# A change to a kernel

A Trainium2 kernel in raw Bass. Each change is traced through the code before it is run; then its result is given, and at the end why.

## The inputs

From the reference program:

~~~python
D_MODEL = 1024
BATCH = 1
SEQ = 512
DEPTH = 2
DEC_BATCH = 8
DEC_SEQ = 8
PAST_LEN = 1024
PAGE_SIZE = 128
N_A_LAYERS = DEPTH // 2
N_B_LAYERS = DEPTH - N_A_LAYERS
D_RNN = D_MODEL
N_LRU_BLOCKS = 8
LRU_BLOCK = D_RNN // N_LRU_BLOCKS
CONV_WIDTH = 4
LRU_C = 8.0
N_HEADS = 8
HEAD_DIM = D_MODEL // (2 * N_HEADS)
V_DIM = 2 * HEAD_DIM
D_FF = 2816
ROPE_THETA = 10000.0
Q_BLOCK = 128
NORM_EPS = 1e-6
N_ADA = 9
kernel_name = "yoco_hawk_diff_attn_macaron_adaln"
~~~

The reference program's inputs, by name, type and shape:

~~~text
x_prompt: float32 [1, 512, 1024]
x_sample: float32 [8, 8, 1024]
c_prompt: float32 [1, 1024]
c_sample: float32 [8, 1024]
state_conv: float32 [1, 8, 3, 1024]
state_h: float32 [1, 8, 1024]
cache_k: float32 [80, 128, 8, 2, 64]
cache_v: float32 [80, 128, 8, 128]
page_table: int32 [8, 8]
ada_w: float32 [2, 1024, 9216]
ada_b: float32 [2, 9216]
norm_g: float32 [2, 3, 1024]
ffn_w_gu: float32 [2, 2, 1024, 5632]
ffn_w_d: float32 [2, 2, 2816, 1024]
a_w_in: float32 [1, 1024, 2048]
a_conv_w: float32 [1, 4, 1024]
a_conv_b: float32 [1, 1024]
a_w_rg: float32 [1, 8, 128, 128]
a_b_rg: float32 [1, 1024]
a_w_ig: float32 [1, 8, 128, 128]
a_b_ig: float32 [1, 1024]
a_lambda: float32 [1, 1024]
a_w_out: float32 [1, 1024, 1024]
kv_ada_w: float32 [1024, 2048]
kv_ada_b: float32 [2048]
kv_norm_g: float32 [1024]
w_kv: float32 [1024, 2048]
b_w_q: float32 [1, 1024, 1024]
b_lambda: float32 [1, 4, 64]
b_subln_g: float32 [1, 128]
b_w_o: float32 [1, 1024, 1024]
final_g: float32 [1024]
~~~

## The kernel

This version passes the check below. Parts that the changes do not touch are left out, as marked.

~~~python
from contextlib import ExitStack
import math
import numpy as np
import concourse.bass as bass
from concourse import mybir
F32 = mybir.dt.float32
F32R = mybir.dt.float32r
I32 = mybir.dt.int32
ALU = mybir.AluOpType
ACT = mybir.ActivationFunctionType
AXX = mybir.AxisListType.X
P = 128
D_MODEL = 1024
SEQ = 512
# ... lines 15 to 18 left out
N_HEADS = 8
HEAD_DIM = 64
# ... lines 21 to 30 left out
T = SEQ + S_TOK
TH = T // 2
PB = SEQ - TH
# ... lines 34 to 82 left out
CREDITS = {"k_out0": 16, "k_out1": 16, "v_out0": 16, "v_out1": 16, "w_done": 2, "w_lo": 2, "s0_free": 2,
           "s1_free": 2,
           "res_tmp": 1, "h_lo": 2,
           "rg_conv": NCV, "rg_scan": 2 * NSC, "rg_gate": NGA, "gates_done": 2, "rope_done": 2, "v_turned": 1,
           "v_ready": 2, "p_ready": 1, "att_ready": 2, "tp_done": 1, "attT_ready": 1, "pv_done": 8, "o_evac": 1,
           "nmx_ready": 1, "kg_done": 2, "ss_full": 1, "sp_ready": 1, "c_ready": 1, "at_done": 1,
           "at_ready": 1, "pvs_done": 1, "os_picked": 1, "os_evac": 1}
def trunk(nc, consts, xT, page_table, ada_w, w_gu, w_d4, w_d6, w_in, w_gate, w_out, w_kv, w_q, w_o, k_cache, v_cache,
# ... lines 91 to 104 left out
    def ffn(layer, which):
# ... lines 106 to 110 left out
        for c, tiles in enumerate(CHUNKS):
# ... lines 112 to 116 left out
            down(src=src, k=tiles, sums=(c == len(CHUNKS) - 1), gate=(tile0 + 8 * chunk0 + 16, 0.5) if c == 0 else None,
                 last=(layer == 1 and which == 1 and c == 3), narrow=True, then_fast=(c < 3), turn_b=(c == 0))
# ... lines 119 to 154 left out
    with ExitStack() as ctx:
# ... lines 156 to 238 left out
        R = region
# ... lines 240 to 251 left out
        oT, ks, vs = R["oT"], R["ks"], R["vs"]
        kh, vh = [R["kh0"], R["kh1"]], [R["vh0"], R["vh1"]]
        q_swapped, q_a, q_b = R["q_swapped"], R["q_a"], R["q_b"]
# ... lines 255 to 260 left out
        ps = ctx.enter_context(nc.psum_tensor("ps", [P, 8, 512], F32))
# ... lines 262 to 292 left out
        def c(name, a=0, b=None):
            at, n = CONST[name]
            return cst[:, at + a:at + (n if b is None else b)]
# ... lines 296 to 301 left out
        sems = {}
# ... lines 303 to 333 left out
        def _(sp):
# ... lines 335 to 341 left out
            def ada_loads(g, half):
# ... lines 343 to 358 left out
                if ADA_ORDER[n][0] in FIRSTS:
                    first = ADA_ORDER[n][0]
                    before = next(s for s in plan if s["kind"] == "norm" and s["u"] == first)
                    if first not in LATE_FIRST and first != 96:
                        sp.wait_ge(sems["w_done"], before["u"] - 4 + CREDITS["w_done"])
# ... lines 364 to 389 left out
            def v_load(b, p):
                page = page_of(b, p, v_cache)
                if b and not (b == 1 and p >= 4):
                    sp.wait_ge(sems["v_used"], N_PAGES * (b - 1) + p + 1)
                to = (vr if b else first_vr)[p]
                sp.dma_start(to[:, :], v_cache[bass.ds(page, 1)].rearrange("o p n -> p (o n)"))\
                    .then_inc(sems[f"v_full{p}"], 16)
            def head_load(h):
# ... lines 398 to 400 left out
                sp.dma_start(kh[j][:, :], kT_out[h, :, 0:SEQ]).then_inc(sems[f"kh_full{j}"], 16)
                sp.dma_start(vh[j][:, :, :], v_prompt[h]).then_inc(sems[f"vh_full{j}"], 16)
            for s in plan:
                u0 = s["u"]
                if s["units"]:
                    for i in range(s.get("loaded", 0) // 2, s["units"] // 2):
                        for j in range(2):
                            unit_load(s["src"], s["row"] + 2 * i + j, u0 + 2 * i + j, j)
                            if s["kind"] == "q" and (i, j) == (1, 0):
                                sp.wait_ge(sems["pt_in"], 16)
                                sp.wait_ge(sems["ada_done"], N_MOD_TILES // 8 - 1)
                                sp.wait_ge(sems["w_done"], u0 + CREDITS["w_done"])
# ... lines 413 to 417 left out
                                sp.dma_start(ks[:, :, :], kT_out[:, :, SEQ:T].rearrange("h p s -> p h s"))\
                                    .then_inc(sems["s_small"], 16)
                                sp.dma_start(vs[:, :, :], v_sample.rearrange("h s e -> s h e"))\
                                    .then_inc(sems["s_small"], 16)
                            if s["kind"] == "rglru":
                                sp.wait_ge(sems["gates_done"], 2 * i + j - 1 + CREDITS["gates_done"])
                                sp.dma_start(gw[j], w_gate[2 * i + j]).then_inc(sems[f"gw_full{j}"], 16)
                if s["kind"] == "q":
# ... lines 426 to 437 stand in the diff
                        v_load(1, p)
                    for g in range(2):
                        k_load(1, g)
                    for n in range(DEC_BATCH):
# ... lines 442 to 447 left out
                        if n + 1 < DEC_BATCH:
                            for p in range(N_PAGES if n else 4):
                                v_load(n + 1, p)
# ... lines 451 to 461 left out
        def _(pe):
            credit(pe, "os_picked", "w_done", "gates_done", "v_turned", "tp_done", "pv_done", "kg_done",
# ... lines 464 to 513 left out
            def first_unit(u, j, norm, sums):
                pe.wait_ge(sems["w_lo"], splits(u) + 1 + CREDITS["w_lo"])
                pe.wait_ge(sems["s0_free"], u + CREDITS["s0_free"])
                pe.wait_ge(sems["s1_free"], u + CREDITS["s1_free"])
                ada_burst(FIRSTS[u])
                last_sums(sums, 1)
                for n in range(2):
                    if n == 1:
                        pe.wait_ge(sems["norm_s"], norm + 1)
                    for k in range(KT):
                        pe.wait_ge(sems["norm_lo"], 16 * norm + 8 * n + k + 1)
                        end = n == 1 and k == KT - 1
                        for t in range(2):
                            mm = part(j, t, n, k, plain_at, KT)
                            if end:
                                mm.then_inc(sems["w_done" if t else "out0_full"], 1)
                ada_turn(FIRSTS[u])
            def first_pair(u, norm, sums, between=None):
# ... lines 532 to 536 left out
                pe.wait_ge(sems["s1_free"], u + CREDITS["s1_free"])
                if sums:
                    last_sums(sums, 1)
                for n in range(2):
                    for m in range(2):
# ... lines 542 to 552 left out
                        for k in range(KT):
                            if m == 0:
                                pe.wait_ge(sems["norm_lo"], 16 * norm + 8 * n + k + 1)
                            for t in range(2):
                                mm = part(m, t, n, k, rhs, KT, bank=m)
                                if k == KT - 1 and n == 1:
                                    mm.then_inc(sems["w_done" if t else "out0_full"], 1)
# ... lines 560 to 567 left out
            def fast_unit(u, f, first):
                def product(i, fresh=False):
                    out = ps[:, (2 if u % 2 else 0) if PRODUCT_BANK[i] is None else PRODUCT_BANK[i], 0:TH]
                    whi, wlo = operand(w_hi, i, u), operand(w_lo, i, u)
                    for k in range(4):
                        high, low = bx[:, PRODUCT_B[i] + k, 0:TH], bx[:, PRODUCT_B[i] + k, TH:T]
                        cols = slice(P * k, P * k + P)
# ... lines 575 to 586 left out
                else:
                    pe.wait_ge(sems["s1_free"], u - 1 + CREDITS["s1_free"])
# ... lines 589 to 591 left out
                    pe.wait_ge(sems["s1_free"], u + CREDITS["s1_free"])
# ... lines 593 to 611 left out
                product(6).then_inc(sems["w_done"], 1)
# ... lines 613 to 617 left out
                pe.wait_ge(sems["s1_free"], u + CREDITS["s1_free"])
# ... lines 619 to 623 left out
                    mm.then_inc(sems["w_done" if n else "half_full"], 1)
# ... lines 625 to 628 left out
                pe.wait_ge(sems["s1_free"], u + CREDITS["s1_free"])
# ... lines 630 to 635 left out
                            mm.then_inc(sems["w_done" if t else "out0_full"], 1)
# ... lines 637 to 666 left out
                pe.wait_ge(sems["s1_free"], u + CREDITS["s1_free"])
                tile_products(j, 1, rhs, 1, k_tiles, None, 0, "w_done", freed)
# ... lines 669 to 679 left out
                pe.wait_ge(sems["s1_free"], u + 1 + CREDITS["s1_free"])
# ... lines 681 to 693 left out
            for s in plan:
# ... lines 695 to 715 left out
                if s["kind"] in ("up", "kv", "q"):
                    after_kv = s["kind"] == "up" and s["rope"] == N_HEADS and s["row"] == 0
                    for m in range(s["units"]):
# ... lines 719 to 724 left out
                        elif s["kind"] == "kv" and m == KT - 1:
                            pe.wait_ge(sems["w_lo"], splits(u) + 1 + CREDITS["w_lo"])
                            pe.wait_ge(sems["s0_free"], u + CREDITS["s0_free"])
                            pe.wait_ge(sems["s1_free"], u + CREDITS["s1_free"])
                            for k in range(KT):
# ... lines 730 to 734 left out
                                mm.then_inc(sems["w_done" if k == KT - 1 else "hh_free"], 1)
# ... lines 736 to 757 left out
                if s["kind"] == "attention":
# ... lines 759 to 836 left out
                    def scores_ahead(t):
                        n, i = t // 4, t % 4
                        if i == 0:
                            pe.wait_ge(sems[f"kh_full{n % 2}"], 16 * (n // 2) + 16)
                        scores(i, n % 2, t)
# ... lines 842 to 846 left out
                    def round_(n, j, more):
                        for i in range(4):
                            t = 4 * n + i
                            if t + 1 < 4 * N_HEADS:
                                scores_ahead(t + 1)
# ... lines 852 to 861 left out
                                sample_turn(n)
                                if more:
                                    page_scores(n + 1, 1)
                            if i >= 2:
                                page_outputs(n, i - 2)
# ... lines 867 to 878 stand in the diff
                    head_sums(N_HEADS - 1)
                    pe.wait_ge(sems["ss_sq"], 1)
                    pe.matmul(ps[:, 4, :], ones, sq_s.rearrange("p h s -> p (h s)"), start=True, stop=True)\
                        .then_inc(sems["ss_sum"], 1)
        @block.scalar
        def _(act):
            credit(act, "rg_gate", "p_ready", "attT_ready", "sp_ready", "at_ready")
            def split_unit(u, j):
                act.wait_ge(sems[f"raw_full{j}"], 16 * (u[0] + 1))
                act.wait_ge(sems["w_done"], u[1] - 1 + CREDITS["w_done"])
                n = width[u[1]]
                act.activation(w_hi[j][:, :, :].rearrange("p k n -> p (k n)")[:, 0:n], raw[j][:, 0:n], ACT.Copy)\
# ... lines 891 to 893 left out
            def high_a11(u, f, first):
                act.wait_ge(sems[f"raw_full{u % 2}"], 16 * (u // 2 + 1))
                if first:
                    act.wait_ge(sems["w_done"], u - 1 + CREDITS["w_done"])
                else:
                    used(f - 1, 1)
                act.activation(operand(w_hi, 0).rearrange("p (k c) -> p k c", c=P), quarter(u % 2, 0, 0), ACT.Copy)\
                   .then_inc(sems["fh_a11"], 1)
            def high_s12(u, f, first):
# ... lines 903 to 905 left out
                act.activation(operands(w_hi, 1), s12, ACT.Copy).then_inc(sems["fh_s12"], 1)
            def high_a12(u, f, first):
                if not first:
                    used(f - 1, 4)
                act.activation(operand(w_hi, 3).rearrange("p (k c) -> p k c", c=P), quarter(u % 2, 0, 1), ACT.Copy)\
                   .then_inc(sems["fh_a12"], 1)
            def high_s34(u, f, first):
                act.wait_ge(sems["f_sum"], 4 * f + 4)
                if first:
                    act.wait_ge(sems["w_done"], u + CREDITS["w_done"])
                else:
                    act.wait_ge(sems["out0_full"], u)
                high = act.activation(operands(w_hi, 4).rearrange("p (a k c) -> p a k c", a=2, c=P), s34_of(u % 2),
                                      ACT.Copy)
                high.then_inc(sems["fh_s34"], 1)
            def high_a22(u, f, first):
                act.wait_ge(sems["w_done"], u - (0 if first else 1) + CREDITS["w_done"])
                act.activation(operand(w_hi, 6, u).rearrange("p (k c) -> p k c", c=P), quarter(u % 2, 1, 1), ACT.Copy)\
                   .then_inc(sems["fh_a22"], 1)
            def turned_hi(n, name):
                act.wait_ge(sems["t_sum"], n)
                row = TURNED[name]
                act.activation(four(bx, row, False), four(bxf, row, True), ACT.Copy).then_inc(sems["t_hi"], 1)
            def split_half(u, j, half):
                if half == 0:
                    act.wait_ge(sems[f"raw_full{j}"], 16 * (u // 2 + 1))
                    act.wait_ge(sems["w_done"], u - 1 + CREDITS["w_done"])
                part = slice(4 * half, 4 * half + 4)
                cols = slice(4 * 256 * half, 4 * 256 * half + 4 * 256)
# ... lines 935 to 947 left out
            def ada_rows(g):
                act.wait_ge(sems["ada_done"], g + 1)
                act.activation(ada_row[g % 2], ps[:, 4 + g % 2, 0:256], ACT.Copy).then_inc(sems["ada_rows"], 1)
# ... lines 951 to 953 left out
            def square_half(st, n):
                act.wait_ge(sems["sq_sum"], 8 * st + KT - 1)
                cols = slice(TH * n, TH * n + TH)
                act.activation(sg[1][:, cols], x[:, KT - 1, cols], ACT.Square).then_inc(sems["sq_last"], 1)
            def statistics(st, n):
                act.wait_ge(sems["sums_full"], 2 * st + n + 1)
                cols = rstd[:, TH * n:TH * n + TH]
# ... lines 961 to 963 left out
                act.activation(cols, cols, ACT.Exp, scale=-0.5).then_inc(sems["rstd_ready"], 1)
            def norm_hi(s, n, k):
                i = 8 * n + k
                wide = PB if n else TH
# ... lines 968 to 971 left out
            def norm_whole(s, n, k):
                i = 8 * n + k
                wide = PB if n else TH
                act.activation(bxf[:, (20 if n else 8) + k, TH:TH + wide], ring[i % 4][:, 0:wide], ACT.Identity,
                               bias=mods[:, s["sh"] + k, 0:1]).then_inc(sems["norm_bf"], 1)
            def norm_first(s, sums, freed):
                act.wait_ge(sems["ada_evac"], s["sh"] // 8 + 1)
                for k in range(KT):
                    if freed and k < KT - 1:
                        act.wait_ge(sems["hh_free"], k + 1)
                    elif freed:
                        act.wait_ge(sems["w_done"], s["u"] + CREDITS["w_done"])
# ... lines 984 to 999 left out
            def pair_hi(u, m, n):
                if n == 0:
                    act.wait_ge(sems["pair_prod"], 2 * ups[u] + m + 1)
                else:
                    act.wait_ge(sems["s1_free"], u + m + 1 + CREDITS["s1_free"])
                act.activation(hn_hi[:, m, TH * n:TH * n + TH], sg[1 - n][:, TH * m:TH * m + TH], ACT.Copy)\
                   .then_inc(sems["h_hi" if n else "pair_hi"], 1)
            def pair_rope(u, m, n):
                kv = u == u_kv
                for t in range(1 if kv else 2):
# ... lines 1010 to 1012 left out
                    else:
                        act.wait_ge(sems["w_done" if t else "out0_full"], count("w_done" if t else "out0_full", u + m + 1))
                        act.wait_ge(sems["pair_rope"], (m if kv else 2 + 2 * m + t) + 1)
                    to, part = (swapped, m) if kv else ((q_swapped, q_a)[m], t)
                    for q in range(4):
                        cp = act.activation(to[32 * q:32 * q + 32, TH * part:TH * part + TH],
                                            ps[32 * (q ^ 1):32 * (q ^ 1) + 32, 2 * t + m, 0:TH], ACT.Copy)
                    cp.then_inc(sems["rope_swap" if n else "pair_swap"], 1)
                if kv:
                    if n == 1:
                        act.wait_ge(sems["w_done"], u + m + 1 + CREDITS["w_done"])
                    act.activation(vraw[m][:, TH * n:TH * n + TH], ps[:, 2 + m, 0:TH], ACT.Copy)\
                       .then_inc(sems["s1_free" if n else "pair_v"], 1)
# ... lines 1026 to 1057 left out
            for at, s in enumerate(plan):
# ... lines 1059 to 1097 left out
                            act.wait_ge(sems["s1_free"], u - 1 + CREDITS["s1_free"])
# ... lines 1099 to 1101 left out
                            act.wait_ge(sems["s1_free"], u + 1 + CREDITS["s1_free"])
                            act.activation(hn_hi[:, 2 * i + j, :], hf[j][:, :], ACT.Copy).then_inc(sems["h_hi"], 1)
                if s["kind"] == "fast":
                    def fast_high(m):
                        act.wait_ge(sems["s1_free"], u0 + m + 1 + CREDITS["s1_free"])
# ... lines 1107 to 1109 left out
                    for m in range(s["units"]):
                        u, f, more = u0 + m, s["fast"] + m, m + 1 < s["units"]
                        bank = 2 if u % 2 else 0
# ... lines 1113 to 1117 left out
                        act.activation(ps[:, 1, 0:TH], ps[:, bank, 0:TH], ACT.Copy).then_inc(sems["f_seed"], 1)
# ... lines 1119 to 1123 left out
                        act.wait_ge(sems["s1_free"], u + CREDITS["s1_free"])
                        act.activation(p5, ps[:, 3, 0:TH], ACT.Copy).then_inc(sems["f_p5"], 1)
# ... lines 1126 to 1139 left out
                if s["kind"] == "down":
                    if "loaded" in s:
                        act.wait_ge(sems["v_used"], N_PAGES * DEC_BATCH)
                    def squares(u, k):
                        act.wait_ge(sems["s0_free"], u + 1 + CREDITS["s0_free"])
                        square(s["stat"], k)
                        if k < KT - 2:
                            act.wait_ge(sems["s1_free"], u + 1 + CREDITS["s1_free"])
                            square(s["stat"], k + 1)
                    for m in range(s["units"]):
# ... lines 1150 to 1156 left out
                        if s.get("turn_b") and m < 2:
                            if m == 0:
                                act.wait_ge(sems["w_done"], u0 + CREDITS["w_done"])
# ... lines 1160 to 1166 left out
                    if s["sums"]:
# ... lines 1168 to 1170 left out
                        act.wait_ge(sems["s1_free"], u0 + s["units"] + CREDITS["s1_free"])
# ... lines 1172 to 1174 left out
                if s["kind"] == "rglru":
# ... lines 1176 to 1183 left out
                    def square_y(n):
                        u = u0 + n
                        act.wait_ge(sems["w_done"], u + 1 + CREDITS["w_done"])
                        act.wait_ge(sems["s1_free"], u + CREDITS["s1_free"])
# ... lines 1188 to 1211 left out
                    def product_hi(n, j):
                        act.wait_ge(sems["rg_scan"], NSC * n + SC["z_sample"] + CREDITS["rg_scan"])
                        act.activation(h_hi[:, n, :], hf[j][:, :], ACT.Copy).then_inc(sems["h_hi"], 1)
# ... lines 1215 to 1239 left out
                if s["kind"] in ("kv", "q"):
# ... lines 1241 to 1248 left out
                    if kv:
                        for j in range(2):
                            act.wait_ge(sems["rope_done"], j + 1 + CREDITS["rope_done"])
# ... lines 1252 to 1254 left out
                    for i in range(1, s["units"] // 2):
                        for j in range(2):
# ... lines 1257 to 1259 left out
                            if kv and 2 * i + j == KT - 1:
                                norm_first(plan[at + 1], 0, True)
                            for t in range(1 if kv else 2):
                                r = s["rope"] + (2 * i + j if kv else 4 * i + 2 * j + t)
# ... lines 1264 to 1269 stand in the diff
                                                        ps[32 * (q ^ 1):32 * (q ^ 1) + 32, 2 * t:2 * t + 2, 0:TH],
                                                        ACT.Copy)
                                cp.then_inc(sems["rope_swap"], 1)
                            if kv:
                                act.wait_ge(sems["w_done"], u + 1 + CREDITS["w_done"])
                                act.wait_ge(sems["v_turned"], 2 * i + j - 1 + CREDITS["v_turned"])
                                act.activation(halves(vraw[j][:, :]), slot(1), ACT.Copy).then_inc(sems["s1_free"], 1)
                            if kv:
                                act.wait_ge(sems["rope_done"], s["rope"] + 2 * i + j + 1 + CREDITS["rope_done"])
# ... lines 1279 to 1282 left out
                if s["kind"] == "attention":
# ... lines 1284 to 1291 left out
                    def turned(i, t):
# ... lines 1293 to 1295 left out
                        act.activation(attT[:, 0:n], ps[:, 6, 0:n], ACT.Copy).then_inc(sems["attT_ready"], 1)
                    def sample_exp(b):
                        act.wait_ge(sems["snmx"], b + 1)
                        act.wait_ge(sems["at_done"], b + CREDITS["at_done"])
                        act.activation(probs[:, 0:PAST_LEN], page_sc, ACT.Exp, bias=nmxs, accum_out=sumss2[:, 0:1])
                        act.activation(probs[:, PAST_LEN:PAST_LEN + S_TOK], new_sc, ACT.Exp, bias=nmxs,
                                       accum_out=sumss2[:, 1:2]).then_inc(sems["sp_ready"], 1)
                    def sample_turned(b):
                        act.wait_ge(sems["at_done"], b + 1 + CREDITS["at_done"])
                        act.wait_ge(sems["pvs_done"], b + CREDITS["pvs_done"])
                        act.activation(aT[:, 0:512], ps[:, 3, :], ACT.Copy)
                        act.activation(aT[0:S_TOK, 512:512 + S_TOK], ps[0:S_TOK, 2, 0:S_TOK], ACT.Copy)\
                           .then_inc(sems["at_ready"], 1)
                    def sample_rows(b):
                        act.wait_ge(sems["pvs_done"], b + 1 + CREDITS["pvs_done"])
                        act.wait_ge(sems["os_picked"], b + CREDITS["os_picked"])
                        act.activation(o_rows, ps[:, 2, 0:256], ACT.Copy).then_inc(sems["os_rows"], 1)
                    def head_square(h):
                        act.wait_ge(sems["o_evac"], h + 1 + CREDITS["o_evac"])
                        act.wait_ge(sems["so_sum"], h)
                        act.activation(o_sq, oT[:, h, 0:SEQ], ACT.Square).then_inc(sems["so_sq"], 1)
                    def head_gain(h):
                        act.wait_ge(sems["so_sum"], h + 1)
                        act.wait_ge(sems["so_n"], h)
                        act.activation(o_rs, ps[:, 1, :], ACT.Ln, scale=1.0 / P, bias=eps_o)\
                           .then_inc(sems["so_ln"], 1)
                        act.wait_ge(sems["so_ln"], h + 1)
                        act.activation(o_rs, o_rs, ACT.Exp, scale=-0.5).then_inc(sems["so_rs"], 1)
                    def head_hi(h):
                        act.wait_ge(sems["kg_done"], 2 * DEC_BATCH + CREDITS["kg_done"])
                        act.wait_ge(sems["so_n"], h + 1)
                        act.activation(h_hi[:, h, 0:SEQ], oT[:, h, 0:SEQ], ACT.Copy).then_inc(sems["h_hi"], 1)
# ... lines 1328 to 1333 stand in the diff
                            if i == 0 and n:
                                sample_rows(n - 1)
                                head_square(n - 1)
                            if i == 1:
                                if n:
                                    head_gain(n - 1)
                                sample_turned(n)
                            if i == 2 and n == 3:
                                split_unit((u0 // 2, u0), 0)
                            if not more:
# ... lines 1344 to 1350 stand in the diff
                    head_square(N_HEADS - 1)
                    head_gain(N_HEADS - 1)
                    act.wait_ge(sems["ss_sum"], 1)
                    act.activation(rs_s.rearrange("p h s -> p (h s)"), ps[:, 4, :], ACT.Ln, scale=1.0 / P, bias=eps_o)\
                       .then_inc(sems["ss_ln"], 1)
                    act.wait_ge(sems["ss_ln"], 1)
                    act.activation(rs_s, rs_s, ACT.Exp, scale=-0.5).then_inc(sems["ss_rs"], 1)
                    head_hi(N_HEADS - 1)
                    act.wait_ge(sems["ss_n"], 1)
                    act.activation(h_hi[:, :, SEQ:T], samples, ACT.Copy).then_inc(sems["ss_hi"], 1)
        @block.vector
        def _(dve):
            credit(dve, "w_lo", "s0_free", "s1_free", "res_tmp", "rg_conv",
                   "rg_scan", "rope_done",
# ... lines 1365 to 1375 left out
            dots = sg[0][:, 0:2 * HEAD_DIM].rearrange("p (a d) -> p a d", a=2)
            dve.tensor_tensor(dots, lp[:, :, 0, :], lp[:, :, 1, :], ALU.mult).then_inc(sems["setup_step"], 1)
            dve.wait_ge(sems["setup_step"], 4)
            dve.tensor_reduce(lam4[:, 0:2], dots, AXX, ALU.add).then_inc(sems["setup_step"], 1)
# ... lines 1380 to 1383 left out
            dve.tensor_scalar(neg_lam, lam4[:, 0:1], -LAM_INIT, None, ALU.add).then_inc(sems["setup_step"], 1)
# ... lines 1385 to 1389 left out
            dve.tensor_scalar(lam4[:, 1:2], lam4[:, 1:2], 1.0, None, ALU.add).then_inc(sems["setup_step"], 1)
# ... lines 1391 to 1401 left out
            dve.scalar_tensor_tensor(row_sign, c("map1"), map_gain[:, 1:2], row_sign, ALU.mult, ALU.add)\
# ... lines 1403 to 1407 left out
            dve.tensor_scalar(z, e, 2.0, None, ALU.add).then_inc(sems["setup_step"], 1)
# ... lines 1409 to 1415 left out
            dve.tensor_scalar(acc, z2, 1.0 / 17, 1.0 / 15, ALU.mult, ALU.add).then_inc(sems["setup_step"], 1)
            dve.wait_ge(sems["setup_step"], 22)
            for i, n in enumerate((13, 11, 9, 7, 5, 3, 1)):
                dve.tensor_tensor(acc, acc, z2, ALU.mult).then_inc(sems["setup_step"], 1)
                dve.wait_ge(sems["setup_step"], 23 + 2 * i)
                dve.tensor_scalar(acc, acc, 1.0 / n, None, ALU.add).then_inc(sems["setup_step"], 1)
# ... lines 1422 to 1426 left out
            dve.scalar_tensor_tensor(acc, acc, 2.0, z, ALU.mult, ALU.add).then_inc(sems["setup_step"], 1)
# ... lines 1428 to 1435 left out
            def split_unit(u, j):
                dve.wait_ge(sems["w_hi"], splits(u) + 1)
                dve.wait_ge(sems["w_done"], u - 1 + CREDITS["w_done"])
# ... lines 1439 to 1456 left out
            def sums_123(u, f):
# ... lines 1458 to 1460 left out
                dve.tensor_tensor(s1, quarter(j, 1, 0), quarter(j, 1, 1), ALU.add).then_inc(sems["f_sum"], 1)
# ... lines 1462 to 1509 left out
            def add_square(st, k):
                dve.wait_ge(sems["sq_full"], 7 * st + k + 1)
                dve.wait_ge(sems["sq_sum"], 8 * st + k + 1)
                dve.tensor_tensor(rstd[:, :], rstd[:, :], sg[k % 2][:, :], ALU.add).then_inc(sems["sq_sum"], 1)
# ... lines 1514 to 1520 left out
            def norm_gain(s, n, k):
                i = 8 * n + k
                cols = slice(TH * n, SEQ if n else TH)
                if "blocks" in s and i >= 4:
                    dve.wait_ge(sems["norm_bf"], 16 * s["ffn"] + i - 3)
                dve.scalar_tensor_tensor(ring[i % 4][:, 0:cols.stop - cols.start], x[:, k, cols], mod_a[:, k, 0:1],
                                         rstd[:, cols], ALU.mult, ALU.mult).then_inc(sems["norm_t"], 1)
            def norm_low(s, n, k):
                i = 8 * n + k
                wide = PB if n else TH
# ... lines 1531 to 1537 left out
            def norm_first(s):
                dve.wait_ge(sems["h_lo"], s["h"] + CREDITS["h_lo"])
                dve.wait_ge(sems["s1_free"], s["u"] - (1 if after_kv(s) else 0) + CREDITS["s1_free"])
# ... lines 1541 to 1550 left out
            def pair_prod(u, m, n):
                if n == 0:
                    dve.wait_ge(sems["pair_gate"], 2 * ups[u] + m + 1)
                else:
                    dve.wait_ge(sems["w_done"], u + m + 1 + CREDITS["w_done"])
                    dve.wait_ge(sems["s0_free"], u + m + 1 + CREDITS["s0_free"])
                both = sg[1 - n][:, TH * m:TH * m + TH]
                dve.tensor_tensor(both, both, ps[:, 2 + m, 0:TH], ALU.mult)\
                   .then_inc(sems["s1_free" if n else "pair_prod"], 1)
            def pair_bank(u, m, n):
                kv = u == u_kv
                for t in range(1 if kv else 2):
                    if n == 0:
                        dve.wait_ge(sems["pair_swap"], (m if kv else 2 + 2 * m + t) + 1)
                    else:
                        dve.wait_ge(sems["rope_swap"], (m if kv else N_HEADS + 2 * m + t) + 1)
                    cols = slice(TH * n, TH * n + TH)
                    out = rk[m][:, cols] if kv else oT[:, 2 * m + t, cols]
                    done = ("s1_free" if t else "s0_free") if n else "pair_bank"
                    dve.scalar_tensor_tensor(out, ps[:, 2 * t + m, 0:TH], 1.0 if kv else HEAD_DIM ** -0.5,
                                             c("cos")[:, cols], ALU.mult, ALU.mult).then_inc(sems[done], 1)
            def pair_turn(u, m, n):
                kv = u == u_kv
                for t in range(1 if kv else 2):
                    half = m if kv else 2 + 2 * m + t
                    whole = m if kv else N_HEADS + 2 * m + t
                    cols = slice(TH * n, TH * n + TH)
                    out = rk[m][:, cols] if kv else oT[:, 2 * m + t, cols]
                    swap, part = (swapped, m) if kv else ((q_swapped, q_a)[m], t)
# ... lines 1580 to 1584 left out
                    if n == 1 and m == 1 and not kv:
                        dve.wait_ge(sems["rope_done"], whole - 1 + CREDITS["rope_done"])
                    dve.scalar_tensor_tensor(b, swap[:, TH * part:TH * part + TH], 1.0 if kv else HEAD_DIM ** -0.5,
                                             c("sin")[:, cols], ALU.mult, ALU.mult)\
                       .then_inc(sems["rope_t2" if n else "pair_t2"], 1)
# ... lines 1590 to 1592 left out
                    else:
                        dve.wait_ge(sems["s1_free" if t else "s0_free"], count("s1_free" if t else "s0_free", u + m + 1))
                        dve.wait_ge(sems["rope_t2"], whole + 1)
                    dve.tensor_tensor(out, out, b, ALU.add).then_inc(sems["rope_done" if n else "pair_rope"], 1)
# ... lines 1597 to 1601 left out
            def norm_second(s):
# ... lines 1603 to 1612 left out
                dve.tensor_tensor(by_kb, by_kb, mods[:, sh:sh + 8, 1:NC_].unsqueeze(3).to_broadcast(
                    [P, KT, DEC_BATCH, DEC_SEQ]), ALU.add).then_inc(sems["norm_sx"], 1)
# ... lines 1615 to 1618 left out
                if "blocks" in s:
                    dve.tensor_tensor(bx[:, 20:24, PB:TH], by_k[:, 0:4, :], bx[:, 12:16, PB:TH].bitcast(F32),
                                      ALU.subtract)
                    dve.tensor_tensor(bx[:, 16:20, TH + PB:T], by_k[:, 4:8, :], bx[:, 16:20, PB:TH].bitcast(F32),
                                      ALU.subtract).then_inc(sems["norm_s"], 1)
                else:
                    dve.tensor_tensor(hh_lo[:, :, SEQ:T], by_k, hh_hi[:, :, SEQ:T].bitcast(F32), ALU.subtract)\
# ... lines 1626 to 1640 left out
            def residual(u, k, t, res, half=None):
                if half:
                    dve.wait_ge(sems["half_full"], half)
                    dve.scalar_tensor_tensor(x[:, k, 0:TH], ps[:, 2 * t, 0:TH], mod_g[:, k, 0:1], x[:, k, 0:TH],
                                             ALU.mult, ALU.add).then_inc(sems["res_half"], 1)
                    dve.wait_ge(sems["w_done"], u + 1 + CREDITS["w_done"])
                else:
                    dve.wait_ge(sems["w_done" if t else "out0_full"], count("w_done" if t else "out0_full", u + 1))
                    dve.scalar_tensor_tensor(x[:, k, 0:TH], ps[:, 2 * t, 0:TH], mod_g[:, k, 0:1], x[:, k, 0:TH],
                                             ALU.mult, ALU.add)
                dve.scalar_tensor_tensor(x[:, k, TH:SEQ], ps[:, 2 * t + 1, 0:PB], mod_g[:, k, 0:1], x[:, k, TH:SEQ],
                                         ALU.mult, ALU.add)
                dve.wait_ge(sems["s0_free" if t else "s1_free"], count("s0_free" if t else "s1_free", u + t))
                dve.tensor_tensor(by_seq(r_tmp), by_seq(ps[:, 2 * t + 1, PB:TH]),
# ... lines 1655 to 1657 left out
                dve.tensor_tensor(x[:, k, SEQ:T], r_tmp, x[:, k, SEQ:T], ALU.add)\
                   .then_inc(sems["s1_free" if t else "s0_free"], 1)
            def rope(u, t, r, scale, out, swap, a, b):
                dve.wait_ge(sems["w_done" if t else "out0_full"], count("w_done" if t else "out0_full", u + 1))
                dve.wait_ge(sems["rope_swap"], r + 1)
                dve.scalar_tensor_tensor(halves(a[:, :]), slot(t), scale, halves(c("cos")), ALU.mult, ALU.mult)\
                   .then_inc(sems["s1_free" if t else "s0_free"], 1)
                dve.scalar_tensor_tensor(b[:, :], swap[:, :], scale, c("sin"), ALU.mult, ALU.mult)\
# ... lines 1666 to 1671 stand in the diff
                dve.wait_ge(sems[f"v_out{j}"], 32 * (m // 2) + CREDITS[f"v_out{j}"])
                dve.tensor_copy(vt[j][:, :], ps[:, 6, :])
                dve.tensor_copy(vts[j][:, :], ps[0:S_TOK, 7, 0:P]).then_inc(sems["v_ready"], 1)
            gates_set = 0
            for at, s in enumerate(plan):
# ... lines 1677 to 1687 left out
                if s["kind"] == "final":
                    for n in range(2):
                        cols = slice(TH * n, TH * n + TH)
                        dve.wait_ge(sems["rstd_ready"], 2 * s["stat"] - 1 + n)
                        for k in range(KT):
                            dve.scalar_tensor_tensor(y[:, k, cols], x[:, k, cols], c("final_g")[:, k:k + 1],
                                                     rstd[:, cols], ALU.mult, ALU.mult).then_inc(sems["y_ready"], 1)
                if s["kind"] == "up":
# ... lines 1696 to 1699 left out
                    for i in range(1 if u0 in pairs else 0, s["units"] // 2):
                        for j in range(2):
# ... lines 1702 to 1706 left out
                            dve.wait_ge(sems["w_done"], u + 1 + CREDITS["w_done"])
                            dve.wait_ge(sems["s0_free"], u + 1 + CREDITS["s0_free"])
                            dve.wait_ge(sems["h_lo"], h - 1 + CREDITS["h_lo"])
                            dve.tensor_tensor(halves(hf[j][:, :]), halves(sg[j][:, :]), slot(1), ALU.mult)\
                               .then_inc(sems["s1_free"], 1)
# ... lines 1712 to 1716 left out
                if s["kind"] == "fast":
                    def product_first(m):
                        u, f = u0 + m, s["fast"] + m
                        dve.wait_ge(sems["w_done"], u + 1 + CREDITS["w_done"])
                        dve.wait_ge(sems["f_gate1"], f + 1)
                        dve.tensor_tensor(hf[m % 2][:, 0:TH], gate1, ps[:, 2 if u % 2 else 0, 0:TH], ALU.mult)\
                           .then_inc(sems["s1_free"], 1)
# ... lines 1724 to 1729 left out
                    for m in range(s["units"]):
                        u, f, more = u0 + m, s["fast"] + m, m + 1 < s["units"]
                        bank = 2 if u % 2 else 0
# ... lines 1733 to 1740 left out
                        dve.tensor_tensor(ps[:, 3, 0:TH], ps[:, bank, 0:TH], p5, ALU.add).then_inc(sems["f_u4"], 1)
# ... lines 1742 to 1748 left out
                        dve.tensor_tensor(c22, ps[:, bank, 0:TH], p5, ALU.add).then_inc(sems["f_c22"], 1)
# ... lines 1750 to 1792 left out
                if s["kind"] == "rglru":
# ... lines 1794 to 1826 left out
                    def gelu(n, j):
                        u = u0 + n
                        dve.wait_ge(sems["rg_gelu"], NGE * n + GE["gelu_tanh"])
                        dve.scalar_tensor_tensor(halves(gy[j][:, 0:T]), halves(gt[:, 0:T]), 1.0, slot(1), ALU.add,
                                                 ALU.mult).then_inc(sems["s1_free"], 1)
                        dve.wait_ge(sems["s1_free"], u + 1 + CREDITS["s1_free"])
# ... lines 1833 to 1852 left out
                    def product(n, j):
# ... lines 1854 to 1860 left out
                        dve.scalar_tensor_tensor(hf[j][:, 0:SEQ], hs[:, 0:SEQ], 0.5, gy[j][:, 0:SEQ], ALU.mult,
                                                     ALU.mult).then_inc(sems["rg_scan"], 1)
                        dve.scalar_tensor_tensor(by_seq(hf[j][:, SEQ:T]), seq_cols(hs, S0, DEC_SEQ), 0.5,
                                                     by_seq(gy[j][:, SEQ:T]), ALU.mult, ALU.mult)\
# ... lines 1865 to 1886 left out
                if s["kind"] in ("kv", "q"):
# ... lines 1888 to 1897 left out
                    for i in range(1, s["units"] // 2):
                        for j in range(2):
# ... lines 1900 to 1902 left out
                            if kv:
# ... lines 1904 to 1908 left out
                                rope(u, 0, s["rope"] + m, 1.0, rk[j][:, :], swapped, rope_a, rope_b)
                                if m:
                                    copy_v(m - 1)
                                if m == KT - 1:
                                    copy_v(m)
# ... lines 1914 to 1920 stand in the diff
                        n = P * (i + 1)
                        dve.wait_ge(sems["sc_full"], t + 1)
                        dve.tensor_tensor(ps[:, 4:6, P * i:P * i + P], ps[:, 4:6, P * i:P * i + P], causal,
                                          ALU.add).then_inc(sems["masked"], 1)
                        dve.wait_ge(sems["masked"], t + 1)
                        dve.wait_ge(sems["nmx_ready"], t + CREDITS["nmx_ready"])
                        dve.wait_ge(sems["p_ready"], t + CREDITS["p_ready"])
                        dve.tensor_reduce(nmx, ps[:, 4:6, 0:n], AXX, ALU.max, negate=True)\
                           .then_inc(sems["nmx_ready"], 1)
                    def differ(i, t):
# ... lines 1931 to 1942 left out
                        dve.scalar_tensor_tensor(att[:, 0:n], pp[i % 2][:, 1, 0:n], rsum[:, 1:2], att[:, 0:n],
                                                 ALU.mult, ALU.add).then_inc(sems["att_ready"], 1)
                    def head_out(h):
                        dve.wait_ge(sems["pv_done"], 4 * h + 4 + CREDITS["pv_done"])
                        dve.tensor_copy(oT[:, h, 0:SEQ], ps[:, 7, :]).then_inc(sems["o_evac"], 1)
                    def sample_mask(b):
                        dve.wait_ge(sems["ss_full"], b + 1 + CREDITS["ss_full"])
                        dve.wait_ge(sems["sp_ready"], b + CREDITS["sp_ready"])
                        dve.tensor_tensor(new_sc, ps[:, 6, 0:S_TOK], c("smask")[:, bass.ds(S_TOK * b, S_TOK)], ALU.add)\
# ... lines 1952 to 1960 left out
                    def sample_coef(b):
                        dve.wait_ge(sems["sp_ready"], b + 1 + CREDITS["sp_ready"])
                        dve.tensor_tensor(sumss, sumss2[:, 0:1], sumss2[:, 1:2], ALU.add).then_inc(sems["srs"], 1)
                        dve.wait_ge(sems["srs"], 3 * b + 1)
                        dve.reciprocal(rss, sumss).then_inc(sems["srs"], 1)
                        dve.wait_ge(sems["srs"], 3 * b + 2)
                        dve.tensor_tensor(coef, rss, row_sign, ALU.mult).then_inc(sems["srs"], 1)
                        dve.wait_ge(sems["srs"], 3 * b + 3)
                        dve.wait_ge(sems["at_done"], b + CREDITS["at_done"])
                        dve.tensor_scalar(cmat, c("comb"), coef, None, ALU.mult).then_inc(sems["c_ready"], 1)
                    def sample_out(b):
                        dve.wait_ge(sems["os_picked"], b + 1 + CREDITS["os_picked"])
                        dve.tensor_copy(oT[:, :, bass.ds(SEQ + DEC_SEQ * b, DEC_SEQ)],
                                        ps[:, 3, 0:S_TOK].rearrange("p (h s) -> p h s", h=N_HEADS))\
                           .then_inc(sems["os_evac"], 1)
                    def head_norm(h):
                        dve.wait_ge(sems["so_rs"], h + 1)
                        dve.wait_ge(sems["o_evac"], h + 1 + CREDITS["o_evac"])
                        dve.scalar_tensor_tensor(oT[:, h, 0:SEQ], oT[:, h, 0:SEQ], gain_o, o_rs, ALU.mult,
                                                 ALU.mult).then_inc(sems["so_n"], 1)
                    def round_(n, more):
                        for i in range(4):
                            if i == 2 and more:
                                sample_mask(n + 1)
                            differ(i, 4 * n + i)
                            if i == 0 and n:
                                head_out(n - 1)
                            if i < 3:
# ... lines 1989 to 1994 stand in the diff
                            maximum(0, 4 * n + 4)
                            sample_coef(n + 1)
                        if n:
# ... lines 1998 to 2007 stand in the diff
                    sample_out(DEC_BATCH - 1)
                    dve.wait_ge(sems["os_evac"], DEC_BATCH + CREDITS["os_evac"])
                    dve.tensor_tensor(sq_s, samples, samples, ALU.mult).then_inc(sems["ss_sq"], 1)
                    head_norm(N_HEADS - 1)
# ... lines 2012 to 2015 left out
                    dve.tensor_tensor(h_lo[:, :, SEQ:T], samples, h_hi[:, :, SEQ:T].bitcast(F32), ALU.subtract)\
                       .then_inc(sems["ss_lo"], 1)
        @block.gpsimd
        def _(pool):
            credit(pool, "h_lo")
            def pair_lo(u, h, m, n):
# ... lines 2022 to 2025 left out
                cols = slice(TH * n, TH * n + TH)
                low = pool.tensor_tensor(hn_lo[:, m, cols], sg[1 - n][:, TH * m:TH * m + TH],
                                         hn_hi[:, m, cols].bitcast(F32), ALU.subtract)
# ... lines 2029 to 2034 left out
            for s in plan:
# ... lines 2036 to 2051 left out
                if s["kind"] == "attention":
                    pool.wait_ge(sems["qbd_zero"], 1)
                    pool.wait_ge(sems["rope_done"], 2 * N_HEADS + CREDITS["rope_done"])
# ... lines 2055 to 2068 left out
def constants():
# ... lines 2070 to 2075 left out
    out["cos"] = np.tile(np.cos(ang), (4, 1))
    out["sin"] = np.tile(np.concatenate([-np.sin(ang), np.sin(ang)]), (2, 1))
# ... lines 2078 to 2098 left out
        both = np.stack([w.reshape(k // P, P, n // P, P) for w in (wa, wb)], axis=3)
# ... lines 2100 to 2157 left out
~~~

## The check

Each version is built for the chip and then run in the instruction-level simulator with its race detector on. The run must end, and the outputs must be finite and agree with the reference within bounds. A version can fail by a data race, a semaphore race, a deadlock, NaN or inf, wrong values, a read of memory that it has not written, or a refusal by the build. The simulator fills memory that was never written with NaN and refuses most reads of bytes that still belong to an earlier tile. The race detector takes semaphore waits and drains, with what follows from them, as order. Queue order serves between TensorE's matmuls and transposes, except in the row-tile case below; on another engine it does not order a compute instruction's write after an earlier compute instruction's read, whatever the distance. It also counts as data races, when nothing orders them, two engines on one PSUM bank and 32-partition quadrant, reads included; two matmuls from different row tiles of one tiling mode into one bank and quadrant; and two Pool instructions in which different Q7 cores both read or both write the same 16 partitions, the cores being counted from each operand's start partition. A wait on an engine's compute instruction covers its earlier compute instructions. Most reads of SBUF or PSUM bytes last written under another tensor's name are refused, padding included.

## Change 1, to the kernel above

~~~diff
--- before.py
+++ after.py
@@ -426,12 +426,11 @@
                     for p in range(4, N_PAGES):
                         sp.wait_ge(sems["w_lo"], splits(u0 + 3 + (p - 4) // 2) + CREDITS["w_lo"])
                         v_load(0, p)
-                    for p in range(4):
-                        sp.wait_ge(sems["hq_free"], 2 + 2 * (p // 2))
-                        v_load(0, p)
                     sp.wait_ge(sems["hq_free"], 6)
                     for h in range(2):
                         head_load(h)
+                    for p in range(4):
+                        v_load(0, p)
                 if s["kind"] == "attention":
                     sp.wait_ge(sems["w_done"], u0 + CREDITS["w_done"])
                     for p in range(4, N_PAGES):
@@ -867,12 +866,13 @@
                             weigh(n, i, j, t)
                     pe.wait_ge(sems["w_done"], u0 + CREDITS["w_done"])
                     pe.wait_ge(sems["ada_evac"], N_MOD_TILES // 8 - 1)
+                    pe.wait_ge(sems["rope_done"], N_HEADS + 1 + CREDITS["rope_done"])
+                    scores_ahead(0)
                     pe.wait_ge(sems["rope_done"], 2 * N_HEADS + CREDITS["rope_done"])
                     pe.wait_ge(sems["s_small"], 32)
                     for g in range(2):
                         page_scores(0, g)
                     new_scores(0, 0)
-                    scores_ahead(0)
                     for n in range(N_HEADS):
                         round_(n, n % 2, n < N_HEADS - 1)
                     pick(N_HEADS - 1)
@@ -1264,6 +1264,18 @@
                                 full = "w_done" if t else "out0_full"
                                 act.wait_ge(sems[full], count(full, u + 1))
                                 act.wait_ge(sems["rope_done"], r + CREDITS["rope_done"])
+                                if r == 2 * N_HEADS - 1:
+                                    for cols, bank, n in ((slice(SEQ, T), 3, PB), (slice(0, TH), 2, 0), (slice(TH, SEQ), 3, 0)):
+                                        if bank == 3 and n == 0:
+                                            act.wait_ge(sems["rope_t2"], r + 1)
+                                        for q in range(4):
+                                            wide = cols.stop - cols.start
+                                            cp = act.activation(q_swapped[32 * q:32 * q + 32, cols],
+                                                                ps[32 * (q ^ 1):32 * (q ^ 1) + 32, bank, n:n + wide],
+                                                                ACT.Copy)
+                                        if bank == 3:
+                                            cp.then_inc(sems["rope_swap"], 1)
+                                    continue
                                 for q in range(4):
                                     to = swapped if kv else q_swapped
                                     cp = act.activation(halves(to[32 * q:32 * q + 32, :]),
@@ -1328,6 +1340,8 @@
                     def round_(n, more):
                         for i in range(4):
                             exps(i, 4 * n + i)
+                            if (n, i) == (0, 0):
+                                sample_exp(0)
                             if i == 3 and more:
                                 sample_exp(n + 1)
                             turned(i, 4 * n + i)
@@ -1344,7 +1358,6 @@
                                 for h in ((), (0, 1, 2), (3, 4), (5, 6))[i]:
                                     head_hi(h)
                     act.preload_act_table_set("natural_log_exp_and_others")
-                    sample_exp(0)
                     for n in range(N_HEADS):
                         round_(n, n < N_HEADS - 1)
                     sample_rows(DEC_BATCH - 1)
@@ -1666,6 +1679,24 @@
                    .then_inc(sems["rope_t2"], 1)
                 dve.wait_ge(sems["rope_t2"], r + 1)
                 dve.tensor_tensor(out, a[:, :], b[:, :], ALU.add).then_inc(sems["rope_done"], 1)
+            def rope_last(u, r, scale, out, swap, a, b):
+                dve.wait_ge(sems["w_done"], u + 1 + CREDITS["w_done"])
+                dve.wait_ge(sems["rope_swap"], r + 1)
+                new = slice(SEQ, T)
+                dve.scalar_tensor_tensor(a[:, new], ps[:, 3, PB:TH], scale, c("cos")[:, new], ALU.mult, ALU.mult)
+                dve.scalar_tensor_tensor(b[:, new], swap[:, new], scale, c("sin")[:, new], ALU.mult, ALU.mult)\
+                   .then_inc(sems["rope_t2"], 1)
+                dve.wait_ge(sems["rope_t2"], r + 1)
+                dve.tensor_tensor(out[:, new], a[:, new], b[:, new], ALU.add).then_inc(sems["rope_done"], 1)
+                dve.wait_ge(sems["rope_swap"], r + 2)
+                for bank, cols in ((2, slice(0, TH)), (3, slice(TH, SEQ))):
+                    last = dve.scalar_tensor_tensor(a[:, cols], ps[:, bank, 0:cols.stop - cols.start], scale,
+                                                    c("cos")[:, cols], ALU.mult, ALU.mult)
+                last.then_inc(sems["s1_free"], 1)
+                dve.scalar_tensor_tensor(b[:, 0:SEQ], swap[:, 0:SEQ], scale, c("sin")[:, 0:SEQ], ALU.mult, ALU.mult)\
+                   .then_inc(sems["rope_t2"], 1)
+                dve.wait_ge(sems["rope_t2"], r + 2)
+                dve.tensor_tensor(out[:, 0:SEQ], a[:, 0:SEQ], b[:, 0:SEQ], ALU.add)
             def copy_v(m):
                 j = m % 2
                 dve.wait_ge(sems["v_turned"], m + 1 + CREDITS["v_turned"])
@@ -1914,7 +1945,10 @@
                             else:
                                 for t in range(2):
                                     h = 4 * i + 2 * j + t
-                                    rope(u, t, s["rope"] + h, HEAD_DIM ** -0.5, oT[:, h, :], q_swapped, q_a, q_b)
+                                    if h == N_HEADS - 1:
+                                        rope_last(u, s["rope"] + h, HEAD_DIM ** -0.5, oT[:, h, :], q_swapped, q_a, q_b)
+                                    else:
+                                        rope(u, t, s["rope"] + h, HEAD_DIM ** -0.5, oT[:, h, :], q_swapped, q_a, q_b)
                 if s["kind"] == "attention":
                     causal = c("causal").unsqueeze(1).to_broadcast([P, 2, P])
                     def maximum(i, t):
@@ -1989,6 +2023,8 @@
                                 maximum(i + 1, 4 * n + i + 1)
                             if i == 0 and n:
                                 sample_out(n - 1)
+                            if i == 0 and n == 0:
+                                sample_coef(0)
                             if i == 2 and more:
                                 sample_max(n + 1)
                         if more:
@@ -1998,10 +2034,9 @@
                             head_norm(n - 1)
                         if n == 3:
                             split_unit(u0, 0)
+                    maximum(0, 0)
                     sample_mask(0)
                     sample_max(0)
-                    sample_coef(0)
-                    maximum(0, 0)
                     for n in range(N_HEADS):
                         round_(n, n < N_HEADS - 1)
                     head_out(N_HEADS - 1)
~~~

### Trace

1. The diff, hunk by hunk.
 - SP, q kind: the `v_load(0, p)` loop for p 0..3 moves behind `head_load(0)` and `head_load(1)`. Its waits `hq_free` 2 and 4 go, and `hq_free` 6 stays in front.
 - PE, attention: `scores_ahead(0)` moves ahead of the `rope_done` 2*N_HEADS and `s_small` waits, under a new wait `rope_done` N_HEADS+1+credit. It touches banks 4 and 5, kh[0] and oT head 0.
 - ACT, q kind: for r = 15 the swap copy becomes three pieces, with two `rope_swap` increments and one wait on `rope_t2`.
 - ACT, attention: `sample_exp(0)` moves behind `exps(0, 0)`.
 - DVE: new `rope_last`, used for head 7. It touches q_a, q_b, q_swapped, oT head 7, banks 2 and 3, `rope_t2`, `rope_done` and `s1_free`.
 - DVE, attention: `maximum(0, 0)` goes first, and `sample_coef(0)` moves into round 0 at i = 0.

2. SP. Reaching 6 on `hq_free` implies 2 and 4, so the dropped waits are subsumed. `v_load` with b = 0 has no other wait, and each page has its own `v_full{p}`. The head loads keep the gate they had. Nothing SP waits on here depends on pages 0..3, and attention outputs need them only at i >= 2.

3. Shapes. T = 576, TH = 288, PB = 224. SEQ:T is 64 columns, read from bank 3 columns 224:288. 0:TH is 288 columns from bank 2. TH:SEQ is 224 columns from bank 3 starting at 0. Each source and destination pair matches. ACT and DVE may both read PSUM, and `scalar_tensor_tensor` has one PSUM input.

4. Which r takes the branch? The base for q is 8, and r = 8 + 4i + 2j + t = 15 at i = j = t = 1. This is h = 7 on DVE. For kv, r stops at 7. `continue` leaves only the t loop, at its last trip, and the kv blocks after it do not apply to q.

5. Do ACT and DVE meet on a bank? ACT copies bank 3 (new columns), raises `rope_swap` to 16, then reads bank 2. DVE waits for `rope_swap` 16 and reads bank 3 into a[:, new]. It writes b[:, new] with the `rope_t2` increment to 16. ACT waits `rope_t2` r+1 = 16 before its second bank 3 read. That wait covers DVE's earlier bank 3 read. DVE waits `rope_swap` 17 before it reads banks 2 and 3 again, and by then ACT's copies are complete. The reads alternate without overlap.

6. Same-engine hazards on DVE. Could a or b be written while the rope of r = 14 still reads them? ACT waits `rope_done` r+credit before its first swap copy, so `rope_swap` 16 follows that add. The add of new columns waits `rope_t2` 16, which covers both products. The second part writes a[:, 0:SEQ] and b[:, 0:SEQ], disjoint from the new columns, and waits `rope_t2` 17 before the add. Only DVE raises `rope_t2`, and only ACT raises the swap counts. The order is closed here.

7. The last add, `out[:, 0:SEQ]`, has no increment, while `rope_done` has already reached its final value. Who relies on that value? PE then runs `page_scores` and `new_scores`, and Pool starts its sample work; the part of oT it reads stands in left-out lines, though the new SEQ:T columns are what batch queries need. PE reads oT[:, 7, 0:SEQ] first at t = 28. By then PE has waited on results of many later DVE instructions, such as `att_ready` from `differ`, and a wait covers earlier ones.

8. Does early `rope_done` free banks 2 and 3 too soon? `sample_turned` takes transposes from banks 3 and 2, `sample_rows` takes bank 2, and `sample_out` takes bank 3. Those remain in use while the next batch's page scores are formed. Scores take 4 and 5, new scores and attention transposes use 6, and outputs use 7. So the two-bank `page_sc` fits banks 0 and 1, although its definition is left out. Banks 0 and 1 belong to t = 0, finished at r = 14. The first sample transpose needs `sp_ready`, which follows `snmx` from DVE after `rope_last`, so bank 2 and 3 reads are done.

9. Could attention tensors reuse q_a, q_b or q_swapped? The regions are left out. `maximum(0, 0)` is DVE's next work: its `masked` wait covers the final add, then `nmx_ready` follows. ACT's exps wait for the maximum, so their writes follow too. `sample_mask(0)` also comes after the `masked` wait. This keeps the order for DVE's own buffers.

10. `scores_ahead(0)`: kv contributes 8 and head 0 the ninth `rope_done`, so 9 + credit 2 = 11 shows head 0 complete, both halves. All increments are DVE's. `w_done` and `ada_evac` waits still stand before it, so banks 4 and 5 are free of the ada rows. `kh_full0` 16 is waited inside. DVE writing other heads touches other bytes of oT.

11. Deadlock over the moved sample work? PE: scores 0, page scores, new scores, then the round, opening with scores 1. DVE: `maximum(0, 0)` needs `sc_full` 1; `sample_mask(0)` and `sample_max(0)` need PE's new scores. ACT: `exps(0, 0)`, then `sample_exp(0)` needs `snmx` 1. DVE: `differ(0, 0)` needs `p_ready`, `maximum(1, 1)` needs `sc_full` 2, then `sample_coef(0)` needs `sp_ready` 1+1. PE's sample turn may need `c_ready`, but scores 1 is issued before it. No cycle appears. `srs` still counts 3 for b = 0 before b = 1.

12. Is bank 0 or 1 overwritten before `sample_exp(0)` reads it? Formerly `att_ready` for t = 0 also implied that exp, and now it does not. `page_scores(1, 1)` stands after `sample_turn(0)`, which reads probs and so must follow `sp_ready`. The place and wait of `page_scores(1, 0)` are left out. `sp_ready` carries a credit used for such reuse, as in `sample_mask`, but the PE line cannot be checked.

13. Weighing. No printed line gives a certain fault. The riskiest new access is the split bank 3 read, closed by `act.wait_ge(sems["rope_t2"], r + 1)` and `dve.wait_ge(sems["rope_swap"], r + 2)`. The unsignalled last add is closed by later DVE signals. The residue is a possible race on page score banks in left-out lines. The forecast is a pass.

Verdict before the run: it passes the check (chance of passing: 77 in 100).

### Result

The version passed the check. It also gave the right result on a Trainium2 chip.

## Why change 1 passed

A near version failed with a data race:

~~~text
PsumBankConflict: PSUM bank conflict (core 0): DVE READ(ps) and the earlier Activation READ(ps) both use PSUM bank 3, partitions 0-31, and nothing orders them: the earlier instruction is Activation instruction #1142 and engine DVE is only synchronized with Activation instructions through #1136.
Prior Instruction I-23114 : ACT Activation out=[dt.float32@q_swapped_set+18720:[[576, 32], [1, 224]]] in=[dt.float32@ps_set+1536:[[4096, 32], [1, 224]], 0, 1, 0] func=ActivationFunctionType.Copy 
[cut]
~~~

From that version to this one:

~~~diff
--- before.py
+++ after.py
@@ -1267,4 +1267,6 @@
                                 if r == 2 * N_HEADS - 1:
                                     for cols, bank, n in ((slice(SEQ, T), 3, PB), (slice(0, TH), 2, 0), (slice(TH, SEQ), 3, 0)):
+                                        if bank == 3 and n == 0:
+                                            act.wait_ge(sems["rope_t2"], r + 1)
                                         for q in range(4):
                                             wide = cols.stop - cols.start
@@ -1687,9 +1689,9 @@
                 dve.wait_ge(sems["rope_t2"], r + 1)
                 dve.tensor_tensor(out[:, new], a[:, new], b[:, new], ALU.add).then_inc(sems["rope_done"], 1)
+                dve.wait_ge(sems["rope_swap"], r + 2)
                 for bank, cols in ((2, slice(0, TH)), (3, slice(TH, SEQ))):
                     last = dve.scalar_tensor_tensor(a[:, cols], ps[:, bank, 0:cols.stop - cols.start], scale,
                                                     c("cos")[:, cols], ALU.mult, ALU.mult)
                 last.then_inc(sems["s1_free"], 1)
-                dve.wait_ge(sems["rope_swap"], r + 2)
                 dve.scalar_tensor_tensor(b[:, 0:SEQ], swap[:, 0:SEQ], scale, c("sin")[:, 0:SEQ], ALU.mult, ALU.mult)\
                    .then_inc(sems["rope_t2"], 1)
~~~

The riskiest point is PSUM bank 3, which ACT and DVE now both read for r = 15. ACT copies columns 224:288 and 0:224 as separate pieces, with DVE's products between them. Two lines alternate the reads. `act.wait_ge(sems["rope_t2"], r + 1)` (16) holds ACT's third piece behind DVE's first read of the new columns. `dve.wait_ge(sems["rope_swap"], r + 2)` (17) holds DVE's second reads behind that piece.

The near version lacked the first wait and placed the second after the bank loop. Its message names ACT #1142 reading `ps_set+1536`, 224 wide, partitions 0-31, and writing `q_swapped_set+18720` = 32*576 + 288. That is the third piece at q = 1. Each piece is four copies, so #1136 is the last copy of the first piece, whose increment gives `rope_swap` 16. Nothing later was known to DVE. The message is cut before DVE's operands. Its read is either the new-column product or the later bank 3 product, and the evidence does not say which. Each added or moved wait orders one of the two.

The deciding rule is the check's, confirmed by the message: two engines on one bank and quadrant must be ordered, reads included. The Trainium skill's PSUM page reports the same hazard on trn2, read against read included.

The trace in hindsight. The forecast was right. Step 5 decided it: it alternates the reads through `rope_t2` 16 and `rope_swap` 17, the two waits that separate the near version from this one. Steps 7, 8, 9 and 12 rested partly on left-out lines: who reads oT's last columns, where `page_sc` lies, which regions alias, and what guards the next page scores. The pass settles those doubts for the simulator's check. The chip run shows a right result but does not by itself prove every order.

To carry over. When one PSUM read is split into pieces that alternate between two engines, check a wait in each direction for every piece of the shared bank and quadrant, even when both sides only read.
